# A change to a kernel

A Trainium2 kernel in raw Bass. Each change is traced through the code before it is run; then its result is given, and at the end why.

## The inputs

From the reference program:

~~~python
D_MODEL = 1024
BATCH = 1
SEQ = 512
DEPTH = 2
SWA_Q_HEADS = 8
SWA_KV_HEADS = 2
SWA_HEAD_DIM = 64
WINDOW = 128
ROT_DIM = SWA_HEAD_DIM // 4
ROPE_THETA = 500000.0
GDN_HEADS = 4
GDN_HEAD_DIM = 128
CONV_K = 4
GDN_CHUNK = 64
RET_HEADS = 4
RET_QK_DIM = 256
RET_V_DIM = 512
RET_CHUNK = 128
XPOS_THETA = 10000.0
N_GROUPS = 4
EXPERTS_PER_GROUP = 8
N_EXPERTS = N_GROUPS * EXPERTS_PER_GROUP
TOP_K = 2
D_EXPERT = 512
MOE_BLOCK = 128
EPS = 1e-6
SWA_Q_W = SWA_Q_HEADS * SWA_HEAD_DIM
SWA_KV_W = SWA_KV_HEADS * SWA_HEAD_DIM
GDN_W = GDN_HEADS * GDN_HEAD_DIM
EVEN_SPLITS = (SWA_Q_W, SWA_KV_W, SWA_KV_W, 3 * GDN_W, GDN_W, GDN_HEADS, GDN_HEADS)
EVEN_IN = SWA_Q_W + 2 * SWA_KV_W + 4 * GDN_W + 2 * GDN_HEADS
EVEN_MIX = SWA_Q_W + GDN_W
RET_QK_W = RET_HEADS * RET_QK_DIM
RET_V_W = RET_HEADS * RET_V_DIM
ODD_SPLITS = (RET_QK_W, RET_QK_W, RET_V_W, RET_V_W)
ODD_IN = 2 * RET_QK_W + 2 * RET_V_W
ODD_MIX = RET_V_W
kernel_name = 'hybrid_swa_gdn_retention_hmoe'
def setup_inputs(seed: int = 0) -> dict:
    key = jax.random.key(seed)
    ks = jax.random.split(key, 24)
    f32 = jnp.float32
    n_even = (DEPTH + 1) // 2
    n_odd = DEPTH // 2
    def normal(k, shape, scale):
        return jax.random.normal(k, shape, f32) * scale
    def gain(k, shape):
        return 1.0 + 0.02 * jax.random.normal(k, shape, f32)
    dt = jnp.exp(jax.random.uniform(ks[5], (n_even, GDN_HEADS), f32, np.log(1e-3), np.log(1e-1)))
    return {
        'x': normal(ks[0], (BATCH, SEQ, D_MODEL), 1.0),
        'ln_mix_even': gain(ks[1], (n_even, D_MODEL)),
        'w_in_even': normal(ks[2], (n_even, D_MODEL, EVEN_IN), D_MODEL ** -0.5),
        'conv_w_even': normal(ks[3], (n_even, CONV_K, 3 * GDN_W), CONV_K ** -0.5),
        'a_log_even': jnp.log(jax.random.uniform(ks[4], (n_even, GDN_HEADS), f32, 1.0, 16.0)),
        'dt_bias_even': dt + jnp.log(-jnp.expm1(-dt)),
        'q_gain_even': gain(ks[6], (n_even, SWA_HEAD_DIM)),
        'k_gain_even': gain(ks[7], (n_even, SWA_HEAD_DIM)),
        'sinks_even': normal(ks[8], (n_even, SWA_Q_HEADS), 1.0),
        'gdn_gain_even': gain(ks[9], (n_even, GDN_HEAD_DIM)),
        'w_out_even': normal(ks[10], (n_even, EVEN_MIX, D_MODEL), EVEN_MIX ** -0.5),
        'ln_mix_odd': gain(ks[11], (n_odd, D_MODEL)),
        'w_in_odd': normal(ks[12], (n_odd, D_MODEL, ODD_IN), D_MODEL ** -0.5),
        'w_out_odd': normal(ks[13], (n_odd, ODD_MIX, D_MODEL), ODD_MIX ** -0.5),
        'ln_ffn': gain(ks[14], (DEPTH, D_MODEL)),
        'w_router_group': normal(ks[15], (DEPTH, D_MODEL, N_GROUPS), D_MODEL ** -0.5),
        'b_router_group': normal(ks[16], (DEPTH, N_GROUPS), 0.01),
        'w_router_expert': normal(ks[17], (DEPTH, D_MODEL, N_EXPERTS), D_MODEL ** -0.5),
        'b_router_expert': normal(ks[18], (DEPTH, N_EXPERTS), 0.01),
        'w_gate': normal(ks[19], (DEPTH, N_EXPERTS, D_MODEL, D_EXPERT), D_MODEL ** -0.5),
        'w_up': normal(ks[20], (DEPTH, N_EXPERTS, D_MODEL, D_EXPERT), D_MODEL ** -0.5),
        'w_down': normal(ks[21], (DEPTH, N_EXPERTS, D_EXPERT, D_MODEL), D_EXPERT ** -0.5),
    }
def setup_inputs(seed=0):
    import zlib
    import numpy as np
    out = dict(_drawn_inputs(seed))
    spreads = {}
    factors = {'k_gain_even': 2.751}
    for name, (base, spread) in spreads.items():
        noise = np.random.default_rng([zlib.crc32(name.encode()), seed]).standard_normal(out[name].shape)
        drawn = base * np.exp(spread * noise) if base else spread * noise
        out[name] = jnp.asarray(drawn.astype(out[name].dtype))
    for name, factor in factors.items():
        out[name] = (out[name] * factor).astype(out[name].dtype)
    return out
~~~

## The kernel

This version passes the check below. Parts that the changes do not touch are left out, as marked.

~~~python
from contextlib import ExitStack
import numpy as np
import concourse.bass as bass
from concourse import mybir
F32 = mybir.dt.float32
F32R = mybir.dt.float32r
I32 = mybir.dt.int32
ALU = mybir.AluOpType
ACT = mybir.ActivationFunctionType
AX = mybir.AxisListType.X
P = 128
D = 1024
SEQ = 512
NT = SEQ // P
KT = D // P
# ... lines 16 to 28 left out
def constants():
    i = np.arange(P)
    same = (i[:, None] // CH) == (i[None, :] // CH)
    even = {
        "ident": np.eye(P),
# ... lines 34 to 47 left out
    half = ADH // 8
# ... lines 49 to 70 left out
def program(nc, x, ln_mix_even, w_in_even, conv_w_even, a_log_even, dt_bias_even, q_gain_even, k_gain_even,
# ... lines 72 to 77 left out
    gains = (ln_mix_even, ln_mix_odd)
    ctx = ExitStack()
    with ctx:
        def sb(name, shape, dt=F32):
            return ctx.enter_context(nc.sbuf_tensor(name, shape, dt))
        def sem(name):
            return ctx.enter_context(nc.semaphore(name))
# ... lines 85 to 89 left out
        X = sb("X", [P, NT, D])
        XN, XN_r = sb_twin("XN", [P, NT, D])
        HT, HT_r = sb_twin("HT", [P, KT, SEQ])
        CE = sb("CE", [P, n_even])
        gmix = sb("gmix", [P, 2, KT])
        sumsq = sb("sumsq", [P, NT])
        rstd = sb("rstd", [P, NT])
        mhalf = sb("mhalf", [P, 64])
        WR = sb("WR", [P, KT, NR])
        br = sb("br", [P, NR])
        gcol = sb("gcol", [P, 2, KT])
        SCR_N = 12600
        CO_AT = SCR_N - n_odd
        SCR, SCR_r = sb_twin("SCR", [P, SCR_N])
        PARAMS = 16 * 7
        PB = [ctx.enter_context(nc.psum_tensor(f"bank{i}", [P, 512], F32)) for i in range(8)]
        def const(name):
            a, b = ce[name]
            return CE[:, a:b]
        ident, ones = const("ident"), const("ones")
        HTU = ring_r[:, 1, :].rearrange("p (k n) -> p k n", k=KT)
        HTU0 = ring_r[:, 4, :].rearrange("p (k n) -> p k n", k=KT)
        WU0 = ring_r[:, 5, :]
        WU = [ring_r[:, 5, :], ring_r[:, 0, :]]
        def split_mm(pe, out, lhs, rhs, first, last):
            for i, (a, b) in enumerate(((0, 0), (0, 1), (1, 0))):
                mm = pe.matmul(out, lhs[a], rhs[b], start=(first and i == 0), stop=(last and i == 2))
            return mm
        class Carve:
            def __init__(self, tensor, size):
                self.t, self.n, self.size = tensor, 0, size
            def __call__(self, n):
                a = self.n
                self.n += n
                assert self.n <= self.size, (self.n, self.size)
                return self.t[:, a:a + n]
        chunks = []
        def slot_of(c):
            return ring[:, c % RING, :]
        def k_rows(w, a, b):
            return w[:, a:b].rearrange("(p k) n -> p k n", p=P)
        w_e = w_in_even[0]
        c_kv = len(chunks)
        chunks.append([(lambda s: s[:, 0:KT * 264].rearrange("p (k n) -> p k n", k=KT)[:, :, 0:256], k_rows(w_e, 512, 768)),
                       (lambda s: s[:, 0:KT * 264].rearrange("p (k n) -> p k n", k=KT)[:, :, 256:264], k_rows(w_e, 2816, 2824))])
        c_q = len(chunks)
        chunks.append([(lambda s: s.rearrange("p (k n) -> p k n", k=KT), k_rows(w_e, 0, 512))])
        gdn_at = []
        for h in range(GH):
            if h == 2:
                chunks += [[]] * 4
            gdn_at.append(len(chunks))
            src = w_e[:, 768:2816].rearrange("(p k) (s n) -> p k s n", p=P, s=4)[:, :, :, h * GD:(h + 1) * GD]
            chunks.append([(lambda s, i=i: s.rearrange("p (k s n) -> p k s n", k=KT, s=4)[:, :, i, :], src[:, :, i, :]) for i in range(4)])
        chunks += [[]] * 2
        c_oute = len(chunks)
        for g in range(2):
            chunks.append([(lambda s: s.rearrange("p (k n) -> p k n", k=4),
                            w_out_even[0, g * 512:(g + 1) * 512, :].rearrange("(p k) n -> p k n", p=P))])
        c_moe = [len(chunks)]
        for i in range(NE // 2):
            chunks += [[None]] * 6
        w_o = w_in_odd[0]
        odd_w = {}
        for h in range(RH):
            src = w_o[:, 0:2048].rearrange("(p k) (s n) -> p k s n", p=P, s=2)[:, :, :, h * RQ:(h + 1) * RQ]
            odd_w["qk", h] = [(lambda s, i=i: s.rearrange("p (k s n) -> p k s n", k=KT, s=2)[:, :, i, :], src[:, :, i, :]) for i in range(2)]
            for name, base in (("v", 2048), ("z", 4096)):
                odd_w[name, h] = [(lambda s: s.rearrange("p (k n) -> p k n", k=KT), k_rows(w_o, base + h * RV, base + (h + 1) * RV))]
            odd_w["out", h] = [(lambda s: s.rearrange("p (k n) -> p k n", k=4),
                                w_out_odd[0, h * RV:(h + 1) * RV, :].rearrange("(p k) n -> p k n", p=P))]
        odd_order = [("qk", 0)]
        for h in range(RH):
            odd_order += [("v", h), ("z", h)] + ([("qk", h + 1)] if h < RH - 1 else []) + [("out", h)]
        odd_at = {}
        RAW = RING // 2
        for j, name in enumerate(odd_order):
            if j and j % RAW == 0:
                chunks += [[]] * (RING - RAW)
            odd_at[name] = (j, len(chunks))
            chunks.append(odd_w[name])
        c_moe.append(len(chunks))
        for i in range(NE // 2):
            chunks += [[None]] * 6
        def landed(c):
            return 16 * sum(len(chunks[d]) for d in range(c % RING, c + 1, RING))
        w_landed = [sem(f"w_landed{s}") for s in range(RING)]
        ident_in, consts_in, params_in, odd_in, gain_in, router_in, gcol_in = (sem(s) for s in (
            "ident_in", "consts_in", "params_in", "odd_in", "gain_in", "router_in", "gcol_in"))
        mhalf_set = sem("mhalf_set")
        turns = sem("turns")
        resid = sem("resid")
        ss_done, rstd_done, xn_done, tr_done, tr_out_a, tr_out_d = (sem(s) for s in (
            "ss_done", "rstd_done", "xn_done", "tr_done", "tr_out_a", "tr_out_d"))
        act_step, dve_step, pool_step = sem("act_step"), sem("dve_step"), sem("pool_step")
        S = {}
        def sg(name):
            if name not in S:
                S[name] = sem(name)
            return S[name]
        class Steps:
            def __init__(self, eng, s):
                self.eng, self.sem, self.n = eng, s, 0
            def __call__(self, ins):
                ins.then_inc(self.sem, 1)
                self.n += 1
            def wait(self):
                self.eng.wait_ge(self.sem, self.n)
            def then(self, ins):
                self(ins)
                self.wait()
        def alone(eng):
            eng.sem_inc(turns, 1)
        R_EVEN, R_MOE0, R_ODD, R_MOE1 = 8, 12, 12 + 32, 12 + 32 + 4
        TR_OUT = (0, 16, 20, 36, 40)
        NORM_BANKS = {0: ((0, 1, 2, 3), (0, 1, 2, 3)), 2: ((6, 7, 0, 1), (2, 3, 4, 5))}
        def x_wait(eng, ph, t):
            if ph == 0:
                eng.wait_ge(sg(f"x_in{t}"), 16)
            else:
                eng.wait_ge(resid, [0, 2 * (t + 1), R_EVEN + t + 1, R_ODD - 8 + 2 * (t + 1)][ph])
        def norm_act(act, ph):
            for t in range(NT):
                square_act(act, ph, t)
        def square_act(act, ph, t):
            x_wait(act, ph, t)
            act.activation(XN[:, t, :], X[:, t, :], ACT.Square, accum_out=sumsq[:, t:t + 1]).then_inc(ss_done, 1)
        def norm_at(ph, q, k):
            cols = (slice(None), k, slice(2 * q * P, 2 * (q + 1) * P))
            bank = PB[NORM_BANKS[ph][q][k // 2]][:, (k % 2) * 2 * P:(k % 2 + 1) * 2 * P]
# ... lines 220 to 226 stand in the diff
                at, bank, gain = norm_at(ph, q, k)
                act.wait_ge(tr_done, 8 * ph + 4 * q + k // 2 + 1)
                act.activation((HTU if ph else HTU0)[at], bank, ACT.Copy, scale=gain).then_inc(tr_out_a, 1)
        def norm_pool(pool, ph, step, tiles=range(NT)):
            for t in tiles:
                if ph and t == 0:
                    pool.wait_ge(*(moe_wait(0, "routed", 1) if ph == 2 else (xn_done, NT * (ph // 2 + 1))))
# ... lines 234 to 263 stand in the diff
        prm = s_(640 + 8 + 4 + 4 + 128)
        cwr, cw = s_(128), s_(48)
        qk_gain, sink_b, alog_b, dtb_b, gdn_gain = prm[:, 0:640], prm[:, 640:648], prm[:, 648:652], prm[:, 652:656], prm[:, 656:784]
        smalls = s_(400)
        sm_n = [0]
        def small(n):
            a = sm_n[0]
            sm_n[0] += n
            assert sm_n[0] <= 400
            return smalls[:, a:a + n]
        g_raw, g_abs, g_e, g_sp, g_val, beta, ea = (small(16) for _ in range(7))
        G_col, GL_col, kd_scale, eG = (small(16) for _ in range(4))
        mixed = s_.n
        A1 = s_(NT * 776).rearrange("p (t n) -> p t n", t=NT)
        qT = s_(4 * SEQ).rearrange("p (j n) -> p j n", j=4)
        kT = s_(SEQ)
        SC = s_(AH * 256).rearrange("p (h n) -> p h n", h=AH)
        PT = s_(AH * 256).rearrange("p (h n) -> p h n", h=AH)
        rt = s_(4 * 320).rearrange("p (a n) -> p a n", a=4)
        a_ss, a_rs = small(40), small(40)
        a_max, a_nmax, a_sum, a_sink, a_rec = (small(8) for _ in range(5))
        QKv = A1[:, :, 0:640]
        sq_tmp = SCR[:, mixed + NT * 776:mixed + NT * 776 + NT * 640].rearrange("p (t n) -> p t n", t=NT)
        G_STAGES = dict(g_by_dve=("g_pre", "g_one", "g_gates", "g_left"), g_by_act=("g_exp", "g_ln"))
        def g_stage(name):
            by = next(k for k, v in G_STAGES.items() if name in v)
            return sg(by), G_STAGES[by].index(name) + 1
        WUQ = ring_r[:, 3, :]
        E_GDN, E_OUT, E_KVQ = 6, 6 + 4 * GH, 6
        def kvq_part(i):
            if i < 2:
                return c_kv, WU0, slice(i * KT * 132, (i + 1) * KT * 132)
            return c_q, WUQ, slice((i - 2) * SLOT // 4, (i - 1) * SLOT // 4)
        def split_kvq_act(act, i):
            c, up, a = kvq_part(i)
            act.wait_ge(w_landed[c], landed(c))
            act.copy(up[:, a], slot_of(c)[:, a]).then_inc(sg("e_upper"), 1)
        def split_kvq_dve(dve, i):
            c, up, a = kvq_part(i)
            dve.wait_ge(sg("e_upper"), i + 1)
            dve.tensor_tensor(ring_r[:, c, a], slot_of(c)[:, a], up[:, a].bitcast(F32), ALU.subtract).then_inc(sg("kvq_lower"), 1)
        def gdn_part(a, n):
            return a.rearrange("p (k s n) -> p k s n", k=KT, s=4)[:, :, n % 4, :]
        def split_gdn_act(act, n):
            if n >= 4 * GH:
                return
            h, i = n // 4, n % 4
            c = gdn_at[h]
            act.wait_ge(w_landed[c % RING], landed(c))
            if n < 4:
                act.wait_ge(sg("a_proj"), 4)
            else:
                act.wait_ge(*((sg("d_z"), h) if i == 3 else (sg("d_proj"), 3 * (h - 1) + i + 1)))
            act.copy(gdn_part(WU0, n), gdn_part(slot_of(c), n)).then_inc(sg("e_upper"), 1)
        def split_gdn_pool(pool, n):
            c = gdn_at[n // 4]
            pool.wait_ge(sg("e_upper"), E_GDN + n + 1)
            pool.tensor_tensor(gdn_part(ring_r[:, c % RING, :], n), gdn_part(slot_of(c), n), gdn_part(WU0, n).bitcast(F32), ALU.subtract).then_inc(sg("e_lower"), 1)
        def oute_part(i):
            return c_oute + i // 4, slice(i % 4 * SLOT // 4, (i % 4 + 1) * SLOT // 4)
        def split_oute_act(act, i):
            c, a = oute_part(i)
            act.wait_ge(sg("d_z"), GH)
            act.wait_ge(w_landed[c % RING], landed(c))
            act.copy(ring_r[:, 4 + i // 4, a], slot_of(c)[:, a]).then_inc(sg("e_upper"), 1)
        def attn_pe(pe):
            for n in range(8):
                c, t = (c_kv, n) if n < 4 else (c_q, n - 4)
                if n in (0, 2):
                    pe.wait_ge(tr_out_d, KT * (n // 2 + 1))
                if n >= 4:
                    pe.wait_ge(sg("a_proj_out"), n - 3)
                width = 264 if n < 4 else 512
                w = [a[:, 0:KT * width].rearrange("p (k n) -> p k n", k=KT) for a in (WU0 if n < 4 else WUQ, ring_r[:, c, :])]
                for k in range(KT):
                    if n % 4 == 0 and k % 2 == 0:
                        pe.wait_ge(sg("kvq_lower"), 1 + k // 4 if n == 0 else 3 + k // 2)
                    mm = split_mm(pe, PB[4 + n % 4][:, 0:width], [a[:, k, t * P:(t + 1) * P] for a in (HTU0, HT_r)], [a[:, k, :] for a in w], k == 0, k == KT - 1)
                mm.then_inc(sg("a_proj"), 1)
# ... lines 343 to 349 stand in the diff
            pe.wait_ge(sg("a_proj_out"), 8)
            for n in range(5):
                gproj_pe(pe, n)
            pe.wait_ge(sg("a_rope"), 1)
            pe.wait_ge(sg("d_conv_ready"), 1)
            for t in range(NT):
                b = PB[2 + t % 2]
                if t >= 2:
                    pe.wait_ge(sg("a_qt_out"), t - 1)
                for j in range(4):
                    pe.transpose(b[:, j * P:(j + 1) * P], QKv[:, t, j * P:(j + 1) * P], ident)
                pe.transpose(PB[6][:, t * P:(t + 1) * P], QKv[:, t, 512:640], ident).then_inc(sg("a_qt"), 1)
            for t in range(NT):
                if t == 0:
                    pe.wait_ge(sg("a_qt_out"), NT + 1)
                    pe.wait_ge(*g_stage("g_left"))
                lo = max(t - 1, 0) * P
                n = (t + 1) * P - lo
                if t:
                    pe.wait_ge(sg("a_masked"), 4 * t)
                for g in range(2):
                    for j in range(4):
                        h = 4 * g + j
                        mm = pe.matmul(PB[h // 2][:, (h % 2) * 256 + 256 - n:(h % 2) * 256 + 256], qT[64 * g:64 * g + 64, j, t * P:(t + 1) * P],
                                       kT[64 * g:64 * g + 64, lo:lo + n], start=True, stop=True)
                        if h % 2:
                            mm.then_inc(sg("a_scores"), 1)
                gproj_pe(pe, 5 + 3 * t)
                gproj_pe(pe, 6 + 3 * t)
                pe.wait_ge(sg("a_exp"), AH * (t + 1))
                for hp in range(4):
                    if hp == 1 or t + hp == 0:
                        g_left_bank(pe, 6 + 3 * t if hp else 2)
                    if hp >= 2:
                        pe.wait_ge(sg("a_pt_out"), 4 * t + hp - 1)
                    for h in (2 * hp, 2 * hp + 1):
                        for b in range(0 if t else 1, 2):
                            mm = pe.transpose(PB[4 + hp % 2][:, (h % 2) * 256 + b * P:(h % 2) * 256 + (b + 1) * P], SC[:, h, b * P:(b + 1) * P], ident)
                    mm.then_inc(sg("a_pt"), 1)
                for h in range(AH):
                    pe.wait_ge(sg("a_pt_out"), 4 * t + h // 2 + 1)
                    if t and h == 0:
                        pe.wait_ge(sg("a_y"), t)
                    for b in range(0 if t else 1, 2):
                        mm = pe.matmul(PB[6][:, h * 64:(h + 1) * 64], PT[:, h, b * P:(b + 1) * P],
                                       A1[:, t - 1 + b, 640 + 64 * (h // 4):704 + 64 * (h // 4)], start=(b == (0 if t else 1)), stop=(b == 1))
                mm.then_inc(sg("a_pv"), 1)
                gproj_pe(pe, 7 + 3 * t)
        def attn_act(act, step):
            for n in range(8):
                t = n % 4
                act.wait_ge(sg("a_proj"), n + 1)
                if n < 4:
                    act.copy(A1[:, t, 512:776], PB[4 + n % 4][:, 0:264]).then_inc(sg("a_proj_out"), 1)
                else:
                    act.copy(A1[:, t, 0:512].rearrange("p (j g d) -> p g j d", j=4, g=2),
                             PB[4 + n % 4][:, :].rearrange("p (g j d) -> p g j d", g=2, j=4)).then_inc(sg("a_proj_out"), 1)
                if n == 3:
                    for i in range(4):
                        split_gdn_act(act, i)
                    act.wait_ge(params_in, PARAMS)
                    act.wait_ge(*g_stage("g_pre"))
                    act.activation(g_e, g_abs, ACT.Exp, scale=-1.0)
                    act.activation(ea[:, 0:4], alog_b, ACT.Exp)
                    act.activation(beta.rearrange("p (t h) -> p t h", t=NT), A1[:, :, 772:776], ACT.Exp, scale=-1.0).then_inc(sg("g_by_act"), 1)
                    act.wait_ge(*g_stage("g_one"))
                    act.activation(g_sp, g_e, ACT.Ln).then_inc(sg("g_by_act"), 1)
            act.wait_ge(sg("a_proj_out"), 8)
            act.activation(sq_tmp, QKv, ACT.Square).then_inc(sg("a_sq"), 1)
            for n in range(5):
                gproj_act(act, n)
            for t in range(NT):
                act.wait_ge(sg("a_qt"), t + 1)
                act.copy(qT[:, :, t * P:(t + 1) * P], PB[2 + t % 2][:, :].rearrange("p (j q) -> p j q", j=4)).then_inc(sg("a_qt_out"), 1)
            act.copy(kT, PB[6][:, :]).then_inc(sg("a_qt_out"), 1)
            split_gdn_act(act, 8)
            for n in range(3):
                gsilu_act(act, n)
            for t in range(NT):
                act.wait_ge(sg("a_max"), t + 1)
# ... lines 430 to 447 left out
        def attn_dve(dve, step):
            dve.wait_ge(params_in, PARAMS)
            dve.wait_ge(consts_in, 16)
# ... lines 451 to 501 left out
            for t in range(NT):
# ... lines 503 to 521 left out
                dve.tensor_tensor(XN[:, t, 0:512].rearrange("p (h d) -> p h d", h=AH), PB[6][:, :].rearrange("p (h d) -> p h d", h=AH),
# ... lines 523 to 527 left out
        zs_at = lambda h: XN[:, :, 512 + h * GD:512 + (h + 1) * GD]
        def g_bank(n):
            return PB[(7, 5, 4, 7, 5)[n] if n < 5 else (7, 5, 7)[(n - 5) % 3]]
        def g_left_bank(eng, n):
            eng.wait_ge(*((sg("d_zs"), n // 4 + 1) if n % 4 == 3 else (sg("d_x"), 3 * (n // 4) + n % 4 + 1)))
# ... lines 533 to 607 left out
        def set_free(eng):
            eng.wait_ge(sg("a_y"), NT)
            eng.wait_ge(sg("d_z"), GH)
        def sq(bank, r, t, n=0):
            return bank[r, (n * NT + t) * HB:(n * NT + t + 1) * HB]
        def gdn_pe(pe):
# ... lines 614 to 628 left out
            def kv(h):
# ... lines 630 to 638 left out
                for s, b in zip((1, 2), kv_banks(h)):
                    for t in range(NT):
                        mm = pe.transpose(b[:, t * P:(t + 1) * P], cv[:, s, t * P:(t + 1) * P], ident)
# ... lines 642 to 699 left out
            def z_transposed(h):
                pe.wait_ge(sg("d_v_out"), nth(h, NT - 1, NT))
                pe.wait_ge(sg("d_zs"), h + 1)
                for t in range(NT):
                    mm = pe.transpose(heads[h].A[:, t * P:(t + 1) * P], zs_at(h)[:, t, :], ident)
# ... lines 705 to 990 left out
        def oute_pe(pe):
            pe.wait_ge(sg("d_y"), GH)
            for n in range(8):
# ... lines 994 to 996 left out
                for j in range(4):
                    mm = pe.transpose(PB[n % 4][:, j * P:(j + 1) * P], XN[:, t, g * 512 + j:(g + 1) * 512:4], ident)
# ... lines 999 to 1019 left out
        def oute_dve(dve):
# ... lines 1021 to 1026 left out
            for n in range(8):
                t, half = n // 2, n % 2
                dve.wait_ge(sg("m_out"), n + 1)
                xs = X[:, t, half * 512:(half + 1) * 512]
# ... lines 1031 to 1038 left out
        XG, XTt = s_(D), s_(D).rearrange("p (k n) -> p k n", k=KT)
        SIL, HHT = s_(512), s_(512)
        YU, YL = r32(s_(D)), r32(s_(D))
# ... lines 1042 to 1067 left out
        def over_done(l, name):
            return next(sg(f"m{l}_over_{eng}") for eng, stages in OVER.items() if name in stages)
# ... lines 1070 to 1081 left out
        def route_pool(pool, l):
# ... lines 1083 to 1085 left out
            pool.dma_start(WR[:, :, 0:NG], k_rows(w_router_group[l], 0, NG)).then_inc(router_in, 16)
            pool.dma_start(WR[:, :, NG:NR], k_rows(w_router_expert[l], 0, NE)).then_inc(router_in, 16)
            pool.dma_start(br[:, 0:NG], b_router_group[l:l + 1, :].to_broadcast([P, NG])).then_inc(router_in, 16)
            pool.dma_start(br[:, NG:NR], b_router_expert[l:l + 1, :].to_broadcast([P, NE])).then_inc(router_in, 16)
# ... lines 1090 to 1092 left out
        def raw_pe(pe, l, t):
# ... lines 1094 to 1100 left out
            for kk in range(2):
                for j in range(4):
                    mm = pe.transpose(raw_bank(t, kk)[:, j * P:(j + 1) * P], X[:, t, 4 * kk + j:D:KT], ident)
# ... lines 1104 to 1129 left out
        def raw_out(eng, copy, l, t, kk):
            ph = 2 * l + 1
            eng.wait_ge(tr_done, 8 * ph + 2 * t + kk + 1)
            if t >= 2:
                eng.wait_ge(*moe_wait(l, f"logits{t - 2}", 1))
# ... lines 1135 to 1139 left out
        def router_act(act, l):
            ph = 2 * l + 1
            act.wait_ge(*((sg("r_tr"), NT * RH) if l else (sg("m_tr"), 8)))
            def upper(t):
                act.wait_ge(rstd_done, NT * ph + t + 1)
                act.activation(by_parity(XNU[:, t, :]), by_pairs(X[:, t, :]), ACT.Copy, scale=rstd[:, t:t + 1]).then_inc(moe_sem(l, "xn_upper"), 1)
# ... lines 1146 to 1152 left out
        def router_gain(dve, l):
            dve.wait_ge(router_in, 64 * (l + 1))
            dve.wait_ge(gcol_in, 16)
            dve.tensor_tensor(WR[:, :, :], WR[:, :, :], gcol[:, l, :, None].to_broadcast([P, KT, NR]), ALU.mult).then_inc(moe_sem(l, "gain"), 1)
        def lower_dve(dve, l, t):
            dve.wait_ge(*moe_wait(l, "xn_upper", t + 1))
            dve.scalar_tensor_tensor(by_parity(XN_r[:, t, :]), by_pairs(X[:, t, :]), rstd[:, t:t + 1], by_parity(XNU[:, t, :].bitcast(F32)),
# ... lines 1160 to 1188 left out
        def route_dve(dve, l, step):
# ... lines 1190 to 1194 left out
            step.then(dve.tensor_tensor(LG, tg(R_BANK[:, 0:NT * NR]), bt(rstd[:, :], NR), ALU.mult))
# ... lines 1196 to 1250 left out
        def xt_mm(pe, g):
            for j in range(4):
                mm = pe.transpose(BX[g][:, j * P:(j + 1) * P], XG[:, g * 512 + j:(g + 1) * 512:4], ident)
# ... lines 1254 to 1257 left out
        def ot_mm(pe):
            for t in range(NT):
                mm = pe.transpose(BOT[:, t * P:(t + 1) * P], OHG[:, t, :], ident)
# ... lines 1261 to 1272 left out
        def ht_mm(pe):
            for j in range(4):
                mm = pe.transpose(BH[:, j * P:(j + 1) * P], SIL[:, j:512:4], ident)
# ... lines 1276 to 1294 left out
        def x_part(m):
            return X[:, m // 2, (m % 2) * 512:(m % 2) * 512 + 512]
# ... lines 1297 to 1302 left out
        def pairs_loop(eng, pair):
            pair(0, 0)
            pair(1, 1)
            with eng.Fori(1, PAIRS // 2 - 1) as q:
# ... lines 1307 to 1589 left out
        def experts_sp(sp, l):
            mats = (w_gate[l], w_up[l], w_down[l])
            def load(i, q):
                c = c_moe[l] + q
                sp.wait_ge(*(released[c - RING] if is_at(i, 0) else freed(l, q, i)))
                src = mats[q // 2].rearrange("e (p k) n -> p e (k n)", p=P)[:, one(2 * i + q % 2), :]
                sp.dma_start(slot_of(c), src.rearrange("p e n -> p (e n)"), max_dma_last_dim=4096).then_inc(w_landed[c % RING], 16)
            for q in range(6):
                load(0, q)
            with sp.Fori(1, PAIRS) as i:
                for q in range(6):
                    load(i, q)
        def overflow_sp(sp, l):
            ms = lambda n: moe_sem(l, n)
            mw = lambda n, v: moe_wait(l, n, v)
            sp.wait_ge(*mw("routed", 1))
            n_most = sp.value_load(cnt[0:1, 0:1], min_val=0, max_val=SEQ)
            with sp.If(n_most > SLOTS):
                sp.wait_ge(*mw("y", NE))
                with sp.Fori(1, SEQ // SLOTS) as b:
                    with sp.Fori(0, PAIRS) as i:
                        n = (b - 1) * PAIRS + i
                        for q, name in enumerate(("v_g0", "v_g1", "v_u0", "v_u1", "v_y0", "v_y1")):
                            src = (w_gate[l], w_up[l], w_down[l])[q // 2].rearrange("e (p k) n -> p e (k n)", p=P)[:, bass.ds(2 * i + q % 2, 1), :]
                            sp.dma_start(w_over(l), src.rearrange("p e n -> p (e n)"), max_dma_last_dim=4096).then_inc(ms("v_w"), 16)
                            sp.wait_ge(*over_wait(l, name, n))
                        alone(sp)
# ... lines 1617 to 1630 left out
        VO = XN[:, 0:2, :].rearrange("p a (b n) -> p (a b) n", b=2)
        ZS = XN[:, 2:4, :].rearrange("p a (b n) -> p (a b) n", b=2)
# ... lines 1633 to 1645 left out
        def split_lower(eng, j, qs=range(4)):
            c = odd_at[odd_order[j]][1]
            for q in qs:
                at = slice(q * SLOT // 4, (q + 1) * SLOT // 4)
                eng.wait_ge(sg("r_upper"), 4 * j + q + 1)
                eng.tensor_tensor(ring_r[:, c % RING, at], slot_of(c)[:, at], WU[j % 2][:, at].bitcast(F32), ALU.subtract).then_inc(sg("r_lower"), 1)
# ... lines 1652 to 1730 left out
        def ret_yt_pe(pe, h, t):
# ... lines 1732 to 1736 left out
            for j in range(4):
                mm = pe.transpose(PB[6 + t % 2][:, j * P:(j + 1) * P], OY[:, t, j:512:4], ident)
# ... lines 1739 to 1756 left out
        def ret_act(act, step):
            act.wait_ge(odd_in, 16)
# ... lines 1759 to 1789 left out
                split_lower(pool, at("z", h))
                split_lower(pool, at("qk", h + 1) if h < RH - 1 else at("out", h))
                pool.wait_ge(sg("r_o_out"), NT * (h + 1))
                step.then(pool.tensor_scalar(r_rs, r_ss, 1.0 / RV, EPS, ALU.mult, ALU.add))
                pool.tensor_tensor(r_rs, r_rs, mhalf[:, 0:NT], ALU.pow).then_inc(sg("r_rstd"), 1)
                if h < RH - 1:
                    split_lower(pool, at("out", h))
                    split_lower(pool, at("v", h + 1))
        def ret_dve(dve, step):
            dve.wait_ge(odd_in, 16)
            cs, sn = const_odd_("xcos"), const_odd_("xsin")
            def rotate(h, which):
                for s, R in which:
                    dve.wait_ge(sg("r_qk"), 2 * h + s + 1)
                    e_, o_ = PB[2 * s][:, :], PB[2 * s + 1][:, :]
                    step(dve.tensor_tensor(rtmp[0], e_, cs, ALU.mult))
                    step(dve.tensor_tensor(rtmp[1], o_, sn, ALU.mult))
                    step(dve.tensor_tensor(rtmp[2], o_, cs, ALU.mult))
                    step(dve.tensor_tensor(rtmp[3], e_, sn, ALU.mult))
                    step.wait()
                    step(dve.tensor_tensor(R[:, 0, :], rtmp[0], rtmp[1], ALU.subtract))
                    dve.tensor_tensor(R[:, 1, :], rtmp[2], rtmp[3], ALU.add).then_inc(sg("r_rot"), 1)
                    step.wait()
                    dve.wait_ge(sg("r_rot"), 2 * h + s + 1)
            def yt_lower(h, t):
                dve.wait_ge(sg("r_yt"), NT * h + t + 1)
                dve.tensor_tensor(YTl[:, t], PB[6 + t % 2][:, :].rearrange("p (j q) -> p j q", j=4), YTr[:, t].bitcast(F32), ALU.subtract).then_inc(sg("r_ytl"), 1)
            both = ((0, QR), (1, KR))
            rotate(0, both)
            for h in range(RH):
                for kt in range(NT):
                    dve.wait_ge(sg("r_in"), NT * h + (kt + 1 if kt < 2 else NT))
                    dve.tensor_tensor(ATr[kt], AT_BANK[kt], const_odd_(f"decay{h}")[:, 0:(NT - kt) * P], ALU.mult).then_inc(sg("r_at"), 1)
                dve.wait_ge(sg("r_rstd"), h + 1)
                for t in range(NT):
                    dve.wait_ge(sg("r_zs"), NT * h + t + 1)
                    dve.scalar_tensor_tensor(OY[:, t, :], OY[:, t, :], r_rs[:, t:t + 1], ZS[:, t, :], ALU.mult, ALU.mult).then_inc(sg("r_y"), 1)
                    if h == RH - 1 and t == 2:
                        yt_lower(h, 0)
                if h < RH - 1:
                    rotate(h + 1, both[0:1])
                for t in range(NT) if h < RH - 1 else range(1, NT):
                    yt_lower(h, t)
                if h < RH - 1:
                    rotate(h + 1, both[1:2])
                for n in range(8):
                    t, half = n // 2, n % 2
                    dve.wait_ge(sg("r_out"), 8 * h + n + 1)
                    xs = X[:, t, half * 512:(half + 1) * 512]
                    dve.wait_ge(resid, R_MOE0 + 8 * h)
                    dve.tensor_tensor(xs, xs, PB[4 + n % 2][:, :], ALU.add).then_inc(resid, 1)
                    if h == RH - 1:
                        if n == 1:
                            router_gain(dve, 1)
                        router_dve(dve, 1, n)
        released = {c_kv: (sg("a_proj"), 4), c_q: (sg("a_proj"), 8)}
        for h in range(GH):
            released[gdn_at[h]] = (sg("d_z"), h + 1)
        for h in (2, 3):
            released[gdn_at[h]] = (sg("d_y"), GH)
        for c in range(c_oute - 2, c_oute):
            released[c] = (sg("m_out"), 8)
        for g in range(2):
            released[c_oute + g] = (sg("m_out"), 8)
        for l in range(2):
            for i in range(PAIRS):
                for q in range(6):
                    released[c_moe[l] + 6 * i + q] = freed(l, q, i + 1)
        for j, name in enumerate(odd_order):
            released[odd_at[name][1]] = left[j]
        for c in range(c_moe[0] + 6 * PAIRS, c_moe[1]):
            if c not in released:
                released[c] = left[-1] if c % RING != 1 else left[odd_at["z", RH - 1][0]]
        stored = sem("stored")
        R_END = (0, R_EVEN, R_MOE0, R_ODD, R_MOE1)[upto]
        block = ctx.enter_context(nc.Block())
        @block.sync
        def _(sp):
            tokens = x[0].rearrange("(t p) d -> p t d", p=P)
            sp.dma_start(X[:, 0, :], tokens[:, 0, :]).then_inc(sg("x_in0"), 16)
# ... lines 1870 to 1875 stand in the diff
                    sp.wait_ge(sg("d_qd"), GH)
                elif c == gdn_at[1]:
                    sp.wait_ge(sg("a_proj"), 8)
                elif c >= RING:
                    sp.wait_ge(*released[c - RING])
                for dst, src in chunks[c]:
                    sp.dma_start(dst(slot_of(c)), src).then_inc(w_landed[c % RING], 16)
            for c in range(c_moe[0]):
                if chunks[c]:
# ... lines 1885 to 1890 stand in the diff
                for c in odd_chunks[0:RAW] if upto > 2 else ():
                    load(c)
                overflow_sp(sp, 0)
            if upto > 2:
                for c in odd_chunks[RAW:]:
                    load(c)
            if upto > 3:
                experts_sp(sp, 1)
                overflow_sp(sp, 1)
            for t in range(NT):
                sp.wait_ge(resid, R_END - NT + t + 1 if upto == 4 else R_END)
                sp.dma_start(out[0].rearrange("(t p) d -> p t d", p=P)[:, t, :], X[:, t, :]).then_inc(stored, 16)
            sp.wait_ge(stored, 16 * NT)
        @block.gpsimd
# ... lines 1905 to 1911 stand in the diff
                             (qk_gain[:, 512:640].rearrange("p (h d) -> p h d", h=AKV), k_gain_even[0:1, None, :].to_broadcast([P, AKV, ADH])),
                             (sink_b, sinks_even[0:1, :].to_broadcast([P, AH])),
                             (alog_b, a_log_even[0:1, :].to_broadcast([P, GH])),
                             (dtb_b, dt_bias_even[0:1, :].to_broadcast([P, GH])),
                             (gdn_gain, gdn_gain_even[0:1, :].to_broadcast([P, GD]))):
                pool.dma_start(dst, src).then_inc(params_in, 16)
            pool.dma_start(cwr[0:48, :], conv_w_even[0].rearrange("i (c n) -> (i c) n", n=P)).then_inc(params_in, 16)
            if upto > 1:
                route_pool(pool, 0)
            if upto > 1:
                pool.dma_start(gcol[:, :, :], ln_ffn.rearrange("l (p k) -> p l k", p=P)).then_inc(gcol_in, 16)
            for n in range(4):
                split_gdn_pool(pool, n)
            attn_pool(pool, step)
            for n in range(4, 4 * GH):
                split_gdn_pool(pool, n)
            gdn_pool(pool, step)
            if upto > 1:
                norm_pool(pool, 1, step)
                pool.wait_ge(*moe_wait(0, "logits3", 1))
                pool.dma_start(SCR[:, CO_AT:SCR_N], const_odd).then_inc(odd_in, 16)
            if upto > 2:
                if upto > 3:
                    route_pool(pool, 1)
                norm_pool(pool, 2, step)
                split_lower(pool, 1)
                ret_pool(pool, step)
            if upto > 3:
                norm_pool(pool, 3, step)
        @block.scalar
        def _(act):
            step = Steps(act, act_step)
            norm_act(act, 0)
            norm_act_out(act, 0, 0)
            for i in range(2):
                split_kvq_act(act, i)
            norm_act_out(act, 0, 1)
            for i in range(2, 6):
                split_kvq_act(act, i)
            attn_act(act, step)
            gdn_act(act, step)
            oute_act(act)
            for l in range(2):
                if upto > 2 * l + 1:
                    router_act(act, l)
                    route_act(act, l)
                    experts_act(act, l, step)
                if l == 0 and upto > 2:
                    norm_act(act, 2)
                    for q in range(2):
                        norm_act_out(act, 2, q)
                    split_act(act, 1)
                    ret_act(act, step)
        @block.vector
        def _(dve):
            step = Steps(dve, dve_step)
            for t in range(3):
                norm_dve(dve, 0, t)
            norm_dve_out(dve, 0, 0, range(2))
            norm_dve(dve, 0, 3)
            norm_dve_out(dve, 0, 0, range(2, KT))
            for i in range(2):
                split_kvq_dve(dve, i)
            norm_dve_out(dve, 0, 1, range(KT))
            for i in range(2, 6):
                split_kvq_dve(dve, i)
            attn_dve(dve, step)
            gdn_dve(dve, step)
            oute_dve(dve)
            for l in range(2):
                if upto > 2 * l + 1:
                    route_dve(dve, l, step)
                    experts_dve(dve, l, step)
                if l == 0 and upto > 2:
                    norm_dve(dve, 2, 2)
                    norm_dve_out(dve, 2, 0, range(2))
                    norm_dve(dve, 2, 3)
                    norm_dve_out(dve, 2, 0, range(2, KT))
                    norm_dve_out(dve, 2, 1, range(KT))
                    ret_dve(dve, step)
# ... lines 1992 to 2009 left out
def kernel(**inputs):
# ... lines 2011 to 2019 left out
    args.append(nc.dram_tensor("out_0_dram", (1, SEQ, D), F32, kind="ExternalOutput").ap())
# ... lines 2021 to 2023 left out
~~~

## The check

Each version is built for the chip and then run in the instruction-level simulator with its race detector on. The run must end, and the outputs must be finite and agree with the reference within bounds. A version can fail by a data race, a semaphore race, a deadlock, NaN or inf, wrong values, a read of memory that it has not written, or a refusal by the build. The simulator fills memory that was never written with NaN and refuses most reads of bytes that still belong to an earlier tile.

## Change 1, to the kernel above

~~~diff
--- before.py
+++ after.py
@@ -220,7 +220,7 @@
             return cols, bank, gmix[:, ph // 2, k:k + 1]
         def norm_act_out(act, ph, q):
             if q == 0:
-                act.wait_ge(gain_in, 32)
+                act.wait_ge(gain_in, 16 * (ph // 2 + 1))
                 if ph:
                     act.wait_ge(*moe_wait(0, "y", NE))
             for k in range(KT):
@@ -234,30 +234,28 @@
                 pool.wait_ge(ss_done, NT * ph + t + 1)
                 step.then(pool.tensor_scalar(rstd[:, t:t + 1], sumsq[:, t:t + 1], 1.0 / D, EPS, ALU.mult, ALU.add))
                 pool.tensor_tensor(rstd[:, t:t + 1], rstd[:, t:t + 1], mhalf[:, 0:1], ALU.pow).then_inc(rstd_done, 1)
-        def gain_pool(pool):
-            for i in range(2):
-                pool.dma_start(gmix[:, i, :], gains[i][0].rearrange("(p k) -> p k", p=P)).then_inc(gain_in, 16)
-        def rstd_diag(t):
-            return XN[:, t, 0:P]
+        def gain_load(eng, i):
+            eng.dma_start(gmix[:, i, :], gains[i][0].rearrange("(p k) -> p k", p=P)).then_inc(gain_in, 16)
         def norm_dve(dve, ph, t):
-            if ph == 0 and t == 0:
-                dve.wait_ge(ident_in, 16)
-                dve.wait_ge(gain_in, 32)
             dve.wait_ge(rstd_done, NT * ph + t + 1)
-            dve.tensor_scalar(rstd_diag(t), ident, rstd[:, t:t + 1], None, ALU.mult).then_inc(xn_done, 1)
+            dve.tensor_scalar(XN[:, t, :], X[:, t, :], rstd[:, t:t + 1], None, ALU.mult).then_inc(xn_done, 1)
         def norm_dve_out(dve, ph, q, ks):
             for k in ks:
                 at, bank, gain = norm_at(ph, q, k)
+                if q + k == 0:
+                    dve.wait_ge(gain_in, 16 * (ph // 2 + 1))
                 dve.wait_ge(tr_out_a, TR_OUT[ph] + KT * q + k - k % 2 + 2)
                 dve.scalar_tensor_tensor(HT_r[at], bank, gain, (HTU if ph else HTU0)[at].bitcast(F32), ALU.mult, ALU.subtract).then_inc(tr_out_d, 1)
         def norm_pe(pe, ph):
             for t in range(NT):
                 q, half = t // 2, t % 2
+                if ph + t == 0:
+                    pe.wait_ge(ident_in, 16)
                 pe.wait_ge(xn_done, NT * (ph // 2) + t + 1)
                 for k in range(KT):
                     if ph == 0 and t == 2 and k % 2 == 0:
                         pe.wait_ge(tr_out_d, k + 2)
-                    mm = pe.matmul(norm_at(ph, q, k)[1][:, half * P:(half + 1) * P], X[:, t, k:D:KT], rstd_diag(t), start=True, stop=True)
+                    mm = pe.transpose(norm_at(ph, q, k)[1][:, half * P:(half + 1) * P], XN[:, t, k:D:KT], ident)
                     if half and k % 2:
                         mm.then_inc(tr_done, 1)
         s_ = Carve(SCR, SCR_N)
@@ -343,7 +341,6 @@
             pe.wait_ge(*g_stage("g_gates"))
             pe.wait_ge(params_in, PARAMS)
             pe.wait_ge(consts_in, 16)
-            pe.wait_ge(ident_in, 16)
             pe.transpose(PB[2][:, 0:48], cwr[0:48, :], ident[0:48, 0:48]).then_inc(sg("d_cw"), 1)
             pe.matmul(PB[0][:, 0:16], const("cum"), g_val, start=True, stop=True)
             pe.matmul(PB[1][:, 0:16], const("chunk"), g_val, start=True, stop=True).then_inc(sg("g_cum"), 1)
@@ -1870,6 +1867,7 @@
             sp.dma_start(ident, const_even[:, 0:P]).then_inc(ident_in, 16)
             for t in range(1, NT):
                 sp.dma_start(X[:, t, :], tokens[:, t, :]).then_inc(sg(f"x_in{t}"), 16)
+            gain_load(sp, 0)
             def load(c):
                 if c in (c_oute, c_oute + 1):
                     sp.wait_ge(sg("d_kk"), GH)
@@ -1885,6 +1883,7 @@
                     load(c)
                 if c == c_q:
                     sp.dma_start(CE[:, P:], const_even[:, P:]).then_inc(consts_in, 16)
+                    gain_load(sp, 1)
             odd_chunks = [odd_at[name][1] for name in odd_order]
             if upto > 1:
                 experts_sp(sp, 0)
@@ -1905,7 +1904,6 @@
         def _(pool):
             step = Steps(pool, pool_step)
             pool.memset(mhalf[:, :], -0.5).then_inc(mhalf_set, 1)
-            gain_pool(pool)
             pool.wait_ge(mhalf_set, 1)
             norm_pool(pool, 0, step)
             for dst, src in ((qk_gain[:, 0:512].rearrange("p (h d) -> p h d", h=AH), q_gain_even[0:1, None, :].to_broadcast([P, AH, ADH])),
~~~

### Trace

1. The hunks, in order.
- `norm_act_out`: the wait on `gain_in` goes from 32 to `16 * (ph // 2 + 1)`, which is 16 for phase 0 and 32 for phase 2.
- `gain_pool` and `rstd_diag` go; `gain_load(eng, i)` arrives. It writes `gmix[:, i, :]` and adds 16 to `gain_in`.
- `norm_dve`: the waits on `ident_in` and `gain_in` go. It now writes all of `XN[:, t, :]` from `X[:, t, :]` times `rstd`, where it wrote a 128-wide diagonal.
- `norm_dve_out`: a new wait on `gain_in`, at `q + k == 0`.
- `norm_pe`: a new wait on `ident_in`; a transpose of `XN[:, t, k:D:KT]` replaces the matmul against the diagonal. PSUM banks come from `NORM_BANKS` as before.
- `attn_pe`: its `ident_in` wait goes.
- sync block: `gain_load(sp, 0)` after the x loads, and `gain_load(sp, 1)` after chunk `c_q`.
- gpsimd block: `gain_pool(pool)` goes.

2. The arithmetic. Before, `X[:, t, k:D:KT].T @ diag(rstd)` gave out[j, p] = X[p, 8j+k] * rstd[p]. Now XN[p, 8j+k] = X * rstd is formed first, and the transpose yields the same element. For k = 0 the columns are 0, 8, ..., 1016, which is 128 of them; for k = 7 they are 7, ..., 1023. The output is `[128, 128]` at `half * P` within a 256-wide slice, all F32. `ident` is `[128, 128]` F32. The values and shapes agree.

3. Does `XN[:, t, :]` have another user at that time? In phase 0, `square_act` writes the Square result there, then raises `ss_done`. Pool waits `ss_done >= t + 1` and raises `rstd_done`; the vector engine waits `rstd_done >= t + 1` before overwriting. So the overwrite comes after ACT's write and after ACT's read of X. X itself had landed for ACT through `x_wait`, and that carries along the same chain. This holds for t = 0, t = 2 and t = 3; in phase 2 the bases are 8 + t + 1. The operands are two-dimensional SBUF tiles and a `[P, 1]` scalar, legal for VectorE.

4. Can a later writer of XN overtake the PE's wider reads? ACT waits `tr_done` up to `8*ph + 4*q + k//2 + 1`, ending at 8 for phase 0 and 24 for phase 2. The last `tr_done` increment is on the last transpose of each tile pair, and the Trainium skill, in "TensorE: Matmul & The Clock Gate", has matmuls complete in program order. The vector engine follows through `tr_out_a`. The attention output into `XN[:, t, 0:512]` comes after both waits on the vector queue, and `zs_at` columns 512 onwards come after the `tr_done` waits wherever ACT writes them. `VO` and `ZS` alias XN in the odd layer; the printed retention chain depends on projections that need `HT`, hence the same `tr_out_d` and `tr_done` chain. No conflict appears here.

5. Does removing the identity wait expose a read of `ident`? The vector engine no longer reads it in the norm. PE waits `ident_in >= 16` at `ph + t == 0`, ahead of its first transpose, and one DMA alone raises `ident_in`. Every later PE use, including the `cwr` transpose in `attn_pe`, follows on that queue. The removed wait is redundant.

6. PSUM reuse. For phase 0, t = 2, PE still waits `tr_out_d >= k + 2` for even k, so 2, 4, 6, 8 before rewriting the banks of q = 0. The transposes cover the same bytes as the matmuls did and nothing accumulates.

7. The gain semaphore, on the issuing side. Both gain loads now sit on the sync queue. Between them are `load(c_kv)`, `load(c_q)` and the constants DMA. In `load`, `c_kv = 0` and `c_q = 1` are not `c_oute`, not `gdn_at[1]`, and fail `c >= RING`, so none of the printed `wait_ge` branches is taken. The first loads carry 2 and 1 DMAs. No wait on `gain_in`, or on anything that follows from the phase 0 norm, stands between `gain_load(sp, 0)` and `gain_load(sp, 1)`. Both transfers can therefore be in flight together, each giving 16 in parts.

8. The waiting side. For phase 0 ACT waits `gain_in >= 16` and reads `gmix[:, 0, k:k+1]` as its scale; the vector engine waits 16 before its first `scalar_tensor_tensor` with the same column. Can 16 be reached without gain 0 having landed? The Trainium skill, in "DMA: Bandwidth & Descriptors", says each engine's +1 arrives independently, that completion is not FIFO for one issuing engine, and that two in-flight DMAs sharing a semaphore can let a wait pass early. For example, 12 increments from load 0 and 4 from load 1 make 16 with 4 parts of gain 0 missing. The position on the same queue does not settle it.

9. Could another wait order it indirectly? ACT reaches its wait after `ss_done` work on x tiles, which have their own semaphores `x_in0` to `x_in3`. `tr_done` derives from X and `ident`. Nothing there depends on the gain transfers. The old code waited for 32, the total of both loads, so no partial mix could satisfy it. The phase 2 wait of 32 is still the full total and is sound.

10. Deadlock check. The total reaches 32 with no engine's help, since both loads are issued ahead of any sync wait that needs the norm. `xn_done` still counts 4 per phase, so Pool's `xn_done` thresholds are unchanged. No hang results.

11. Weighing. The data path, XN ownership, identity and PSUM all close. What remains is `gain_in >= 16` with two unordered 16-increments in flight on one semaphore, present on every schedule as an ambiguous wait; stale gain data would be its consequence only on some schedules. The forecast is that the detector reports a semaphore race on `gain_in` first.

Verdict before the run: it fails with a semaphore race (chance of passing: 8 in 100).

### Result

The version failed with a semaphore race.

~~~text
SemaphoreRace: Activation (I-681) waits for semaphore $110 gain_in >= 16, which can be met by SP (I-61) (incremented it to 16) and also by SP (I-66) (incremented it to 32): on hardware the wait may pass after either.
~~~

## Trying a fix

Step 8 found it: SP (I-61) is `gain_load(sp, 0)`, SP (I-66) is `gain_load(sp, 1)`, and Activation (I-681) is the phase 0 `gain_in >= 16`. The second load must be ordered after the first one's increments; a wait before it does so without another semaphore.

~~~diff
--- before.py
+++ after.py
@@ -1884,4 +1884,5 @@
                 if c == c_q:
                     sp.dma_start(CE[:, P:], const_even[:, P:]).then_inc(consts_in, 16)
+                    sp.wait_ge(gain_in, 16)
                     gain_load(sp, 1)
             odd_chunks = [odd_at[name][1] for name in odd_order]
~~~

With the wait, no increment of the second load can precede the full 16 of the first, so both phase 0 waits, on ACT and on the vector engine, are unambiguous. The total stays 32 for phase 2. The first load needs no other engine, so the sync queue cannot deadlock there. The remaining risk is a hidden fault in the wider XN writes, whose left-out users in the experts and retention are unseen. Chance of passing: 88 in 100.

The patched version passed the check.

The run confirms that the race on `gain_in` is gone and that no other fault showed in the simulator; it was not run on a chip. The patch cures the fault. It also orders more than the fault needs: the sync queue holds `gain_load(sp, 1)` and all later loads until gain 0 has landed, which a semaphore per gain would avoid. No other printed wait needs the same mend. No run tested the change's other hunks alone.

## Why change 1 failed

A wait for at least a count is sound when every increment it does not count is ordered after the wait, or after the increments it counted. Before the change every wait on `gain_in` asked for 32, the total of both loads, so no mix of the two could meet it early.

On a chip the early pass could do harm: by the Trainium skill's page "DMA: Bandwidth & Descriptors", ACT or the vector engine could read a stale `gmix` column. How likely that is is not known.

The trace in hindsight. Step 8 decided it, with step 7 showing that no wait on `gain_in` stands between the two loads; both hold. Step 4 rested partly on left-out lines: the writers of `zs_at` and the retention projections behind `VO` and `ZS`. So did step 10's four `xn_done` increments in phase 2, since the printed vector block calls `norm_dve` there only for tiles 2 and 3. The patched version's pass shows that the XN overwrite, the moved `ident_in` wait and the bank reuse met no objection in the simulator; it does not settle the chip.

To carry over. When a wait on a shared DMA semaphore is lowered from the full total to one load's share, check whether a later load on that semaphore can be issued before the first has fully landed; issue order on one queue does not separate them.
